# A change to a kernel

A Trainium2 kernel in raw Bass. Each change is traced through the code before it is run; then its result is given, and at the end why.

## The inputs

From the reference program:

~~~python
D_MODEL = 1024
BATCH = 1
SEQ = 256
DEPTH = 2
CHUNK = 64
N_A_LAYERS = DEPTH // 2
N_B_LAYERS = DEPTH - N_A_LAYERS
GMLP_BLOCK = 128
GMLP_WIDTH = D_MODEL
GMLP_GROUPS = 8
GMLP_GROUP_DIM = GMLP_WIDTH // GMLP_GROUPS
N_HEADS = 16
HEAD_DIM = D_MODEL // N_HEADS
LEFT_CHUNKS = 8
BAND = (LEFT_CHUNKS + 1) * CHUNK
PAD = LEFT_CHUNKS * CHUNK
REL_CLIP = 128
REL_SIZE = 2 * REL_CLIP + 1
D_FF = ((8 * D_MODEL // 3 + 127) // 128) * 128
CONV_WIDTH = 3
EPS = 1e-6
NEG_INF = -1e30
HEAD_DIM_2 = 64
N_HEADS_2 = D_MODEL // HEAD_DIM_2
FOX_HEADS = N_HEADS_2 // 2
SWA_HEADS = N_HEADS_2 - FOX_HEADS
SWA_KV_HEADS = max(1, SWA_HEADS // 4)
SWA_WINDOW = 128
Q_BLOCK = 128
DSA_HEADS = N_HEADS_2
DSA_KV_HEADS = max(1, DSA_HEADS // 4)
IDX_HEADS = 8
IDX_DIM = 64
DSA_TOPK_MAX = 256
D_FF_2 = 2816
N_EXPERTS = 8
TOP_K = 2
D_FF_EXPERT = 1408
ROPE_THETA = 10000.0
NORM_EPS = 1e-6
N_EVEN = (DEPTH + 1) // 2
N_ODD = DEPTH // 2
EVEN_IN = sum(EVEN_SPLITS)
ODD_IN = sum(ODD_SPLITS)
def setup_inputs(seed=0):
    out = dict(first_inputs(seed))
    for name, value in second_inputs(seed + 1).items():
        if name != "x":
            out[name + "_2"] = value
    return out
def setup_inputs(seed=0):
    import zlib
    import numpy as np
    out = dict(_drawn_inputs(seed))
    spreads = {}
    factors = {'a_v_norm_g': 3.639,
     'a_b_s': 3.695,
     'kv_norm_g': 4.077,
     'b_norm_g': 8.0,
     'f_conv_b': 3.828,
     'e_norm_mix_2': 3.711,
     'e_sinks_2': 6.449,
     'o_norm_mix_2': 3.004,
     'o_router_b_2': 20.397,
     'o_norm_ffn_2': 3.457}
    for name, (base, spread) in spreads.items():
        noise = np.random.default_rng([zlib.crc32(name.encode()), seed]).standard_normal(out[name].shape)
        drawn = base * np.exp(spread * noise) if base else spread * noise
        out[name] = __import__('jax').numpy.asarray(drawn.astype(out[name].dtype))
    for name, factor in factors.items():
        out[name] = (out[name] * factor).astype(out[name].dtype)
    return out
~~~

## The kernel

This version passes the check below. Parts that the changes do not touch are left out, as marked.

~~~python
from contextlib import ExitStack
import concourse.bass as bass
from concourse import mybir
F32 = mybir.dt.float32
F32R = mybir.dt.float32r
I32 = mybir.dt.int32
U32 = mybir.dt.uint32
ALU = mybir.AluOpType
ACT = mybir.ActivationFunctionType
AXX = mybir.AxisListType.X
P = 128
D = 1024
S = 256
NT = S // P
KT = D // P
DH = 64
NH = D // DH
FF = 2816
FK = FF // P
FE = 1408
NE = 8
W = 512
# ... lines 23 to 25 left out
AHEAD = 2
EXP = 18
EPS = 1e-6
NEG = -1e30
GONE = -3e38
E_IN = 2312
O_IN = 2120
E_ORDER = (3, 4, 0, 1, 2)
G_ORDER = (2, 3, 0, 1)
O_ORDER = (3, 4, 0, 1, 2)
# ... lines 36 to 50 left out
C_GA, C_GKV, C_GB, C_GF0, C_GF1, C_GEM, C_GEF, C_GOM, C_GOF = (KT * n for n in range(9))
C_CW = 9 * KT
C_CB = C_CW + 2 * 3 * 2 * FK
C_BS = C_CB + 2 * 2 * FK
C_AB = C_BS + KT
C_C = C_AB + 2 * 6 * KT
C_END = C_C + KT
# ... lines 58 to 61 left out
def slots_of(kt, w):
    if kt * w <= SLOT:
        return [kt]
    return ([kt % 4] if kt % 4 else []) + [4] * (kt // 4)
ADA = 24
class Plan:
    def __init__(self):
        self.width, self.kind, self.q, self.at, self.qat, self.ada = [], [], [], {}, {}, []
        self.nq = 0
        left = [ADA, ADA]
        def add(widths, layer=None, first=0):
            for i, w in enumerate(widths):
# ... lines 74 to 77 left out
                if layer is not None and i >= first and i % 2 and left[layer]:
# ... lines 79 to 83 left out
                    self.ada.append((len(self.kind) - 1, layer, n))
        def begin(name):
            self.at[name], self.qat[name] = len(self.kind), self.nq
        def proj(name, n, order=None, kt=KT, layer=None, first=0):
            begin(name)
# ... lines 89 to 97 stand in the diff
        proj("attn_out", D, layer=0)
        proj("up1", 2 * FF)
        proj("down1", D, kt=FK, layer=0)
        assert not left[0]
# ... lines 102 to 120 left out
    def up(self, name, k=1):
        self.n[name] = self.n.get(name, 0) + k
        return self(name)
# ... lines 124 to 134 left out
def build_program(nc, x_in, cols_in, rows_in, vg_in, fg1_in, fg_in, pos_in, ws_in, toep_in, rw_in, stream_in, out):
    PL = Plan()
    AT, QAT = PL.at, PL.qat
    ctx = ExitStack()
    with ctx:
# ... lines 140 to 142 left out
        def sem(name):
            if name not in sems:
                sems[name] = ctx.enter_context(nc.semaphore(name))
            return sems[name]
        h = sb("h", [P, NT, D])
        tok = sb("tok", [P, 3 * NT * D])
        xhi = sb("xhi", [P, KT, S], F32R)
        xlo = sb("xlo", [P, KT, S], F32R)
# ... lines 151 to 154 left out
        ident = sb("ident", [P, P])
        ones = sb("ones", [P, P])
# ... lines 157 to 159 left out
        cols = sb("cols", [P, C_END])
# ... lines 161 to 166 left out
        acc = sb("acc", [P, W])
        st = sb("st", [P, 64])
# ... lines 169 to 171 left out
        ps = ctx.enter_context(nc.psum_tensor("ps", [P, 8, 512], F32))
# ... lines 173 to 184 left out
        with nc.sbuf_tensor("ahi", [P, FK, S], F32R) as ahi, nc.sbuf_tensor("alo", [P, FK, S], F32R) as alo:
# ... lines 186 to 188 left out
        TA, TB, TC = (tok[:, n * NT * D:(n + 1) * NT * D].rearrange("p (t d) -> p t d", t=NT) for n in range(3))
        te = tok[:, 0:NT * E_W].rearrange("p (t d) -> p t d", t=NT)
        to = tok[:, 0:NT * O_IN].rearrange("p (t d) -> p t d", t=NT)
        xT_c = tok[:, 2 * NT * D:3 * NT * D].rearrange("p (k s) -> p k s", k=KT)
        ab = tok[:, 2048:3072].rearrange("p (t c) -> p t c", t=NT)
# ... lines 194 to 199 left out
        SM_C, PT_C = (sm_0, sm_1, two_of(tok[:, 0:768])), (two_of(tok[:, 1024:1792]), two_of(tok[:, 2048:2816]))
# ... lines 201 to 211 left out
        ws = lf[:, 0:1024].rearrange("p (g j) -> p g j", g=KT)
        wsT = lf[:, 1024:2048].rearrange("p (g i) -> p g i", g=KT)
        vg = lf[:, 2048:3072]
        xT_b = lf[:, 0:2048].rearrange("p (k s) -> p k s", k=KT)
# ... lines 216 to 242 left out
        CHUNKED = [head(half(qT, hh, hh // 2), half(kT, hh, hh // 2), TC[:, :, hh * DH:(hh + 1) * DH],
                        lambda t, hh=hh: bias[:, hh, S - (t + 1) * P:S], hh) for hh in range(NH)]
        EVEN = ([head(fqT[:, hh], fkT[:, hh], te[:, :, E_FV + hh * DH:E_FV + (hh + 1) * DH],
# ... lines 246 to 250 left out
        for units, bufs in ((CHUNKED, SM_C), (EVEN, SM_E), (ODD, SM_O)):
# ... lines 252 to 260 left out
        def _(sp):
            sp.dma_start(h[:, :, :], x_in.rearrange("o (t p) d -> p (o t) d", p=P)).then_inc(sem("x_landed"), 16)
            sp.dma_start(cols[:, :], cols_in).then_inc(sem("cols_landed"), 16)
            def load(s, i=None, src=None):
# ... lines 265 to 267 left out
                src = s if src is None else src
                at = stream_in[src, :, 0:w] if i is None else stream_in[bass.ds(i * EXP + src, 1), :, 0:w].rearrange("o p n -> p (o n)")
# ... lines 270 to 292 left out
            sp.dma_start(TC[:, 0, :], fg_in.to_broadcast([P, D])).then_inc(sem("fg_landed"), 16)
            for t in range(NT):
                sp.wait_ge(sem("y_ready"), t + 1)
                sp.dma_start(out[0, t * P:(t + 1) * P, :], TA[:, t, :]).then_inc(sem("stored"), 16)
            sp.wait_ge(sem("stored"), 16 * NT)
        @block.gpsimd
        def _(g):
            g.memset(ident[:, :], 0.0).then_inc(sem("pool"), 1)
            g.memset(ones[:, :], 1.0).then_inc(sem("pool"), 1)
# ... lines 302 to 315 left out
            g.wait_ge(sem("h_added"), 4)
            g.dma_start(bias, toep_in).then_inc(sem("toep_landed"), 16)
            g.wait_ge(sem("toep_landed"), 16)
            g.memset(bias[0:DH, :, P + DH:S], NEG).then_inc(sem("bias_ready"), 1)
        @block.tensor
        def _(pe):
# ... lines 322 to 329 left out
            def product(width, kt, xh, xl, tiles=NT, i=None, at_slot=None, early=False, mid=None, after=None):
                pr_ = chunk_n[0] % 2
                chunk_n[0] += 1
                if T.n.get("acc", 0) > 1:
                    pe.wait_ge(sem("acc_free"), T("acc", 1))
                k0 = 0
                parts = slots_of(kt, width)
                for j, n in enumerate(parts):
# ... lines 338 to 344 left out
                    for t in range(NT):
                        for k in range(n):
                            kk = k0 + k
                            last = mm3(ps[:, 2 * pr_ + t, 0:width], xh[:, kk, t * P:(t + 1) * P], xl[:, kk, t * P:(t + 1) * P],
# ... lines 349 to 369 stand in the diff
                        late()
                    while 2 * made[0] < k:
# ... lines 372 to 378 stand in the diff
                    if t and wait:
                        wait()
                    for k in range(4):
                        last = pe.transpose(trb(k // 2)[:, k % 2, t * P:(t + 1) * P], src[:, t, k * P:(k + 1) * P], ident[:, :])
                        if t and k % 2:
                            last.then_inc(sem("tr"), 1)
                            T.up("tr")
                for r in range(2):
                    pe.wait_ge(sem("tr_free"), T("tr", 1))
                    for t in range(NT):
                        for k in range(2):
                            kk = 4 + 2 * r + k
                            last = pe.transpose(trb(r)[:, k, t * P:(t + 1) * P], src[:, t, kk * P:(kk + 1) * P], ident[:, :])
                    last.then_inc(sem("tr"), 1)
                    T.up("tr")
            def rounds(srcs, first=0):
                for r in range(0, len(srcs), 2):
                    n = first + r // 2
                    if T.n.get("tr", 0) - (n > 0) > 0:
                        pe.wait_ge(sem("tr_free"), T("tr", 1 if n else 0))
                    for k in range(r, min(r + 2, len(srcs))):
                        for t in range(NT):
                            src = srcs[k](t)
                            last = pe.transpose(trb(n % 2)[0:src.shape[1], k - r, t * P:(t + 1) * P], src, ident[:, :])
                    last.then_inc(sem("tr"), 1)
                    T.up("tr")
            def norm_tail(src):
                pe.wait_ge(sem("xn"), T.up("xn"))
                tail(src, lambda: pe.wait_ge(sem("xn"), T.up("xn")))
            def x_ready():
                pe.wait_ge(sem("x_ready"), T.up("x_ready", 2))
                late_x[0] = True
            def transposes(n, i=None):
                pe.wait_ge(sem("tok_ready"), T.up("tok_ready"))
                pe.wait_ge(sem("tr_free"), T("tr"))
                for f in range(n):
                    for t in range(NT):
                        last = pe.transpose(ps[:, 6 + f // 2, (f % 2) * S + t * P:(f % 2) * S + (t + 1) * P],
# ... lines 417 to 430 stand in the diff
                    return
                if turned[0]:
                    pe.wait_ge(sem("ada_taken"), turned[0])
# ... lines 434 to 438 left out
            def broadcast_gates():
                pe.wait_ge(sem("gwide"), T.up("gwide"))
                pe.wait_ge(sem("acc_free"), T("acc"))
# ... lines 442 to 448 stand in the diff
                cols_made = turned_before(name)
                if cols_made:
                    pe.wait_ge(sem("ada_taken"), cols_made)
# ... lines 452 to 469 left out
                def values(p):
                    g = p // 2
                    if p % 2 == 0 and g >= 2:
                        pe.wait_ge(sem("att_o"), bg + g - 1)
                    pe.wait_ge(sem("att_c0"), b + p + 1)
                    pe.wait_ge(sem("att_c1"), b + p + 1)
                    for kk in range(NT):
                        for e in range(2):
                            o = ps[e * DH:(e + 1) * DH, 2 * (1 - sc) + g % 2, p % 2 * S + kk * P:(p % 2 + 1) * S]
                            m = pe.matmul(o, units[2 * p + e]["v"][:, kk, :], pT[p % 2][:, e, kk * S:kk * P + S],
                                          start=kk == 0, stop=kk == NT - 1)
                    m.then_inc(sem("att_pv"), 1)
# ... lines 482 to 490 left out
                def groups(j, k):
                    if j == 0:
                        pe.wait_ge(sem("att_o"), bg + 2)
# ... lines 494 to 531 stand in the diff
            proj(W, after=lambda j: two(TB, 2 + j))
            pe.wait_ge(sem("acc_free"), T("acc", 1))
            two(TA, 0)
            two(TA, 1)
            pe.wait_ge(sem("acc_free"), T("acc"))
# ... lines 537 to 545 stand in the diff
            pe.wait_ge(sem("gates_ready"), 1)
            width = [w for _, w in chunks_of(E_IN, E_ORDER)]
            te_of = lambda c, w=P: (lambda t: te[:, t, c:c + w])
            proj(width[0])
# ... lines 550 to 563 left out
            def fox_heads(j):
                if j == 0:
                    pe.wait_ge(sem("fox_ready"), 1)
                    pe.wait_ge(sem("acc_free"), T("acc"))
# ... lines 568 to 573 left out
            pe.wait_ge(sem("acc_free"), T("acc"))
# ... lines 575 to 582 left out
            width = [w for _, w in chunks_of(O_IN, O_ORDER)]
# ... lines 584 to 590 left out
            pe.wait_ge(sem("acc_free"), T("acc"))
            for u in range(16):
# ... lines 593 to 596 left out
                pe.matmul(ps[:, 2 + u % 4, 0:(t + 1) * P], iqT[r0:r0 + DH, ih // 2, t * P:(t + 1) * P],
                          ikT[r0:r0 + DH, 0:(t + 1) * P], start=True, stop=True).then_inc(sem("ix_psum"), 1)
# ... lines 599 to 605 left out
            pe.wait_ge(sem("acc_free"), T("acc"))
# ... lines 607 to 610 left out
            pe.wait_ge(sem("acc_free"), T("acc"))
# ... lines 612 to 660 left out
                    m.then_inc(sem("w_used"), 1)
# ... lines 662 to 681 left out
                    m.then_inc(sem("w_used"), 1)
# ... lines 683 to 703 left out
            pe.sem_inc(sem("w_used"), AHEAD)
# ... lines 705 to 732 left out
        def _(act):
            T = Tally()
            act.dma_start(ws, ws_in.rearrange("o g i j -> i (o g) j")).then_inc(sem("ws_landed"), 16)
            act.dma_start(gates[:, 0, :], fg1_in.to_broadcast([P, D])).then_inc(sem("fg1_landed"), 16)
            act.dma_start(vg, vg_in.to_broadcast([P, D])).then_inc(sem("consts_landed"), 16)
# ... lines 738 to 743 left out
            def split(n, i=None, per=0):
                while pos[0] < min(n, top[0]):
                    q = pos[0]
                    pos[0] += 1
                    s = PL.s_of[q]
                    w = PL.width[s]
                    act.wait_ge(sem(f"landed{s % RAW}"), 16 * (s // RAW + 1) if i is None else i * (16 * (EXP // RAW)) + 16 * (s // RAW + 1))
# ... lines 751 to 769 stand in the diff
                    if scale is None:
                        act.activation(dst[:, 2 * r:2 * r + 2, :], trb(r % 2), ACT.Copy).then_inc(sem("tr_free"), 1)
                        continue
                    for j in range(2):
                        k = 2 * r + j
                        kw = {} if shift is None else dict(bias=shift[:, k:k + 1])
                        m = act.activation(dst[:, k, :], trb(r % 2)[:, j, :], ACT.Identity, scale=scale[:, k:k + 1], **kw)
                    m.then_inc(sem("tr_free"), 1)
            def copies(dsts, scale=1.0, first=0):
                for r, d in enumerate(dsts, first):
                    act.wait_ge(sem("tr"), T.up("tr"))
                    src = trb(r % 2)[0:d.shape[0], 0:d.shape[1], :]
                    act.activation(d, src, ACT.Copy, scale=scale).then_inc(sem("tr_free"), 1)
            chunk_n = [0]
            def next_pair(w=W):
                chunk_n[0] += 1
                return pair((chunk_n[0] - 1) % 2, w)
            def chunk(slots=2):
# ... lines 788 to 793 stand in the diff
                if heads:
                    src = src.rearrange("p t (h d) -> p t h d", h=heads)
                act.activation(dst, src, func, scale=scale).then_inc(sem("acc_free"), 1)
            def residual(kt=KT):
                for _ in range(2):
                    used[0] += len(slots_of(kt, W))
# ... lines 800 to 805 stand in the diff
                cb = C_CB + layer * 2 * FK
                def evac(first=False):
# ... lines 808 to 814 stand in the diff
                    for f in range(4):
                        c = (f % 2) + (f // 2) * FK + 2 * j
                        sc, bi = cols[:, cw + 4 * FK + c:cw + 4 * FK + c + 1], cols[:, cb + c:cb + c + 1]
                        m = act.activation(conv[:, f, :], ps[:, 6 + f // 2, (f % 2) * S:(f % 2 + 1) * S], ACT.Identity,
                                           scale=sc, bias=bi)
# ... lines 820 to 823 left out
                evac(first=True)
                for j in range(n - 1):
                    evac()
# ... lines 827 to 833 stand in the diff
                    act.wait_ge(sem("sg_used"), T("sg_used"))
                act.activation(sg[:, :, 0:m], next_pair(2 * m)[:, :, m:2 * m], ACT.Silu).then_inc(sem("silu"), 1)
                T.up("sg_used")
            def gated_ffn():
                n = FK // 2
                for j in range(n):
                    evac_gated(256)
                residual(FK)
                T.up("tr", n)
            def attention(units, pT):
# ... lines 844 to 856 left out
                def copy(p):
# ... lines 858 to 860 left out
                    act.activation(pT[p % 2][:, 1, :], ps[:, 7, 0:3 * P], ACT.Copy).then_inc(sem("att_c1"), 1)
                def hi(g):
                    act.wait_ge(sem("att_pv"), b + 2 * g + 2)
                    act.activation(xhi[:, 2 * g:2 * g + 2, :], ps[:, 2 * (1 - sc) + g % 2, :].rearrange("p (k s) -> p k s", k=2),
                                   ACT.Copy).then_inc(sem("att_oh"), 1)
# ... lines 866 to 873 left out
                split(used[0] + SPL)
                hi(3)
                T.up("att", n)
# ... lines 877 to 893 stand in the diff
                    act.wait_ge(sem("angle"), 1)
                    for table, k in ((sinT, 1), (cosT, 3)):
# ... lines 896 to 926 stand in the diff
                act.activation(gates[:, :, :].rearrange("p m (n c) -> p (m n) c", c=W), ps[:, 0:4, :], ACT.Copy)\
                    .then_inc(sem("gates_ready"), 1)
            act.wait_ge(sem("h_normed"), NT)
            stats(h, False)
# ... lines 931 to 936 left out
            act.activation(lgf[:, 1], lgf[:, 2], ACT.Exp, scale=-1.0).then_inc(sem("lgf_act"), 1)
# ... lines 938 to 960 left out
            for n, (c, w) in enumerate(chunks_of(O_IN, O_ORDER)):
                take(to[:, :, c:c + w], w=w)
                if n == 1:
                    act.wait_ge(sem("rope_done"), 2)
                    act.activation(ikd[:, :, 0, :], to[:, :, 2048:2112], ACT.Copy)
                    act.activation(ikd[:, :, 1, :], to[:, :, 2048:2112], ACT.Copy).then_inc(sem("kd_ready"), 1)
# ... lines 967 to 989 left out
            def take_gathered(between=lambda: None):
                for b in range(2):
# ... lines 992 to 994 left out
                    for k in range(4):
                        kk = 4 * b + k
                        m = act.activation(xg[:, kk, :], ps[:, 5 + 2 * b, k * P:(k + 1) * P], ACT.Identity,
                                           scale=scl2[:, 1, 1, kk:kk + 1], bias=shf2[:, 1, 1, kk:kk + 1])
# ... lines 999 to 1003 left out
                act.wait_ge(sem("w_used"), i * EXP + used[0])
# ... lines 1005 to 1018 left out
                act.wait_ge(sem("w_used"), i * EXP + used[0])
# ... lines 1020 to 1064 left out
        def _(dve):
# ... lines 1066 to 1068 left out
            def link(ins):
                ins.then_inc(sem("dve"), 1)
                dve.wait_ge(sem("dve"), T.up("dve"))
            top = [QAT["end"]]
            seen = [0]
            def split(n, i=None, per=0):
                while pos[0] < min(n, top[0]):
                    q = pos[0]
                    pos[0] += 1
                    s = PL.s_of[q]
                    w = PL.width[s]
                    dve.wait_ge(sem("hi_done"), q + 1 if i is None else i * per + (q + 1))
                    dve.tensor_tensor(wlo[:, q % SPL, 0:w], raw[:, s % RAW, 0:w], whi[:, q % SPL, 0:w].bitcast(F32),
                                      ALU.subtract).then_inc(sem("lo_done"), 1)
                    if s + 1 < len(PL.kind) and PL.kind[s + 1] == "a":
                        modulate(s + 1)
            def modulate(s):
                _, layer, n = PL.ada[seen[0]]
# ... lines 1087 to 1113 left out
            def ada_cols(g):
                layer, c = divmod(g, ADA // 2)
# ... lines 1116 to 1118 left out
                dst = (shf2, scl2, gcol)[kind][:, layer, part, half:half + 4]
                m = dve.tensor_tensor(dst, ps[:, 4, 0:4], cols[:, b0:b0 + 4], ALU.add)
                if kind == 1:
                    link(m)
                    g0 = (C_GEM, C_GEF, C_GOM, C_GOF)[2 * layer + part] + half
                    m = dve.scalar_tensor_tensor(dst, dst, 1.0, cols[:, g0:g0 + 4], ALU.add, ALU.mult)
                m.then_inc(sem("ada_taken"), 1)
            def chunk(wait=True, slots=2):
                used[0] += slots
# ... lines 1128 to 1137 stand in the diff
                    if gain is None:
                        m = dve.tensor_scalar(dst[:, t, :], src[:, t, :], st[:, 6 + t:7 + t], None, ALU.mult)
# ... lines 1140 to 1147 stand in the diff
                    x = src[:, 2 * r:2 * r + 2, :]
                    link(dve.tensor_copy(xhi[:, 2 * r:2 * r + 2, :], x))
                    dve.tensor_tensor(xlo[:, 2 * r:2 * r + 2, :], x, xhi[:, 2 * r:2 * r + 2, :].bitcast(F32), ALU.subtract)\
                        .then_inc(sem("x_ready"), 1)
            chunk_n = [0]
            def next_pair():
                chunk_n[0] += 1
                return (chunk_n[0] - 1) % 2
            def skip(n, slots=2):
                for _ in range(n):
                    chunk(wait=False, slots=slots)
                    next_pair()
            def add_h(pr_, n, t, gate=None):
                hs = h[:, t, n * W:(n + 1) * W]
                if gate is None:
                    return dve.tensor_tensor(hs, ps[:, 2 * pr_ + t, :], hs, ALU.add)
# ... lines 1164 to 1170 stand in the diff
                for t in range(NT):
                    m = add_h(pr_, 0, t, gate)
# ... lines 1173 to 1178 stand in the diff
                        dve.wait_ge(sem("t0_done"), T.up("t0_done"))
                    else:
                        dve.wait_ge(sem("w_used"), used[0])
                    add_h(pr_, 1, t, gate).then_inc(sem("h_added"), 1)
# ... lines 1183 to 1188 stand in the diff
                def convolve(j):
                    dve.wait_ge(sem("conv_a"), T.up("conv_a"))
                    for tap, d in ((1, 1), (0, 2)):
                        for f in range(4):
                            c = cw + tap * 2 * FK + (f % 2) + (f // 2) * FK + 2 * j
                            o = conv[:, f, d:S]
                            src = ps[:, 6 + f // 2, (f % 2) * S:(f % 2 + 1) * S - d]
# ... lines 1196 to 1212 left out
                def evac():
                    chunk(wait=False)
                    next_pair()
                    dve.wait_ge(sem("tok_ready"), T.up("tok_ready"))
                    dve.sem_inc(sem("acc_free"), 1)
                    T.up("acc")
                evac()
                for j in range(n - 1):
                    evac()
# ... lines 1222 to 1228 stand in the diff
                hi, lo = ahi[:, 2 * j:2 * j + f, :], alo[:, 2 * j:2 * j + f, :]
                link(dve.tensor_copy(hi, src))
                dve.tensor_tensor(lo, src, hi.bitcast(F32), ALU.subtract).then_inc(sem("a_ready"), 1)
                dve.wait_ge(sem("a_ready"), T.up("a_ready"))
                dve.sem_inc(sem("tr_free"), 1)
            def multiply(m, first=False):
                chunk(wait=False)
# ... lines 1236 to 1239 left out
                dve.tensor_tensor(ab[:, :, 0:m], pair(pr_, m), sg[:, :, 0:m], ALU.mult).then_inc(sem("tok_ready"), 1)
                dve.wait_ge(sem("tok_ready"), T.up("tok_ready"))
                dve.sem_inc(sem("acc_free"), 1)
                dve.sem_inc(sem("sg_used"), 1)
                T.up("acc")
            def gated_ffn(gate):
                n = FK // 2
                multiply(256, first=True)
                for j in range(n - 1):
                    multiply(256)
                    turn_in(j, 2)
                split(used[0] + SPL)
                turn_in(n - 1, 2)
                residual(gate, kt=FK)
            def widen_gates(layer):
                take_cols((layer + 1) * (ADA // 2))
                dve.wait_ge(sem("ada_taken"), (layer + 1) * (ADA // 2))
                g = gcol[:, layer, :, :].rearrange("p m k -> p (m k)").unsqueeze(2).to_broadcast([P, 2 * KT, P])
                dve.tensor_copy(gwide, g).then_inc(sem("gwide"), 1)
            def attention(units, name, sm, pT):
# ... lines 1260 to 1263 left out
                def mask(p):
# ... lines 1265 to 1267 left out
                    for u in (2 * p, 2 * p + 1):
                        first = st[:, 8 + u:9 + u] if units is EVEN and u >= 8 else -GONE
                        for t in range(NT):
                            m = dve.tensor_tensor_reduce(units[u]["sm"][:, parts(t)], ps[:, (4 if p % 2 else 2 * sc) + u % 2, parts(t)],
                                                         units[u]["mask"](t), -1.0, first, ALU.add, ALU.min, neg_max(u, t))
# ... lines 1273 to 1283 left out
                def copy(p):
# ... lines 1285 to 1287 left out
                    dve.tensor_copy(pT[p % 2][:, 0, :], ps[:, 6, 0:3 * P]).then_inc(sem("att_c0"), 1)
# ... lines 1289 to 1306 left out
            def rope(v, heads, t, rt=rt):
# ... lines 1308 to 1312 left out
                dve.tensor_tensor(r[0], x1, cb, ALU.mult)
                dve.tensor_tensor(r[1], x2, sb_, ALU.mult)
                dve.tensor_tensor(r[2], x2, cb, ALU.mult)
                link(dve.tensor_tensor(r[3], x1, sb_, ALU.mult))
# ... lines 1317 to 1327 stand in the diff
            NF = DH // 2
            link(dve.tensor_copy(st[:, 24:26], posi[:, :]))
            for t in range(NT):
                m = dve.tensor_scalar(rot[:, 0, t * NF:(t + 1) * NF], rows[:, R_IF:R_IF + NF], st[:, 24 + t:25 + t], None, ALU.mult)
            link(m)
            for k, quarter in ((1, 0.0), (3, 0.25)):
# ... lines 1334 to 1336 left out
                link(dve.scalar_tensor_tensor(rot[:, k, :], rot[:, 2, :], -TWO_PI_B, rot[:, k, :], ALU.mult, ALU.add))
                link(dve.scalar_tensor_tensor(rot[:, k, :], rot[:, 2, :], -TWO_PI_C, rot[:, k, :], ALU.mult, ALU.add))
                link(dve.tensor_scalar(rot[:, k, :], rot[:, k, :], quarter * 2 * PI, 3.1415925, ALU.add, ALU.min))
                m = dve.tensor_scalar(rot[:, k, :], rot[:, k, :], -3.1415925, None, ALU.max)
# ... lines 1341 to 1379 stand in the diff
            widen_gates(0)
            tail(xT_c)
            skip(2)
            T.up("acc", 2)
            dve.wait_ge(sem("acc_free"), T("acc"))
# ... lines 1385 to 1389 left out
            dve.tensor_scalar(lgf[:, 2], lgf[:, 1], 1.0, None, ALU.add).then_inc(sem("lgf"), 1)
# ... lines 1391 to 1404 left out
            dve.tensor_scalar(of_head(E_FK, DH + 1), cum, -1.0, None, ALU.mult).then_inc(sem("fox_ready"), 1)
# ... lines 1406 to 1419 left out
            dve.wait_ge(sem("acc_free"), T("acc"))
# ... lines 1421 to 1425 left out
            def rotate(first, heads):
                dve.wait_ge(sem("acc_free"), T.up("acc"))
# ... lines 1428 to 1452 left out
            for n in range(TOPK // 8):
                src = score if n == 0 else left
# ... lines 1455 to 1531 left out
            def product(j, i):
                m = 256 if j < 5 else P
                used[0] += 2
                split(used[0] + AHEAD, i, EXP)
                dve.wait_ge(sem("x_silu"), T.up("x_silu"))
                dve.tensor_tensor(abx[:, j % 2, 0:m], ps[:, (2, 0, 1)[j % 3], 0:m], sgx[:, 0:m], ALU.mult).then_inc(sem("x_tok"), 1)
# ... lines 1538 to 1615 left out
                dve.tensor_tensor(h[:, t, :], macc[:, t, :], h[:, t, :], ALU.add).then_inc(sem("h_added"), 1)
# ... lines 1617 to 1628 left out
    def proj(w, order=None):
        kt = w.shape[0] // P
        blocks = w.reshape(kt, P, -1)
        for c, n in chunks_of(w.shape[1], order):
            k0 = 0
            for m in slots_of(kt, n):
                put(blocks[k0:k0 + m, :, c:c + n])
                k0 += m
    def side_by_side(up, gate, width=256):
# ... lines 1638 to 1662 left out
    for s, layer, n in pl.ada:
# ... lines 1664 to 1675 left out
    cols = np.concatenate([by_feature(v) for v in (
        a["a_norm_g"], a["kv_norm_g"], a["b_norm_g"], a["f_norm_g"][0], a["f_norm_g"][1],
        a["e_norm_mix_2"], a["e_norm_ffn_2"], a["o_norm_mix_2"], a["o_norm_ffn_2"],
        a["f_conv_w"], a["f_conv_b"], a["a_b_s"], a["e_ada_b_2"], a["o_ada_b_2"], a["c_2"])], axis=1)
# ... lines 1680 to 1695 left out
~~~

## The check

Each version is built for the chip and then run in the instruction-level simulator with its race detector on. The run must end, and the outputs must be finite and agree with the reference within bounds. A version can fail by a data race, a semaphore race, a deadlock, NaN or inf, wrong values, a read of memory that it has not written, or a refusal by the build. The simulator fills memory that was never written with NaN and refuses most reads of bytes that still belong to an earlier tile.

## Change 1, to the kernel above

~~~diff
--- before.py
+++ after.py
@@ -89,9 +89,9 @@
             add([k * w for _, w in chunks_of(n, order) for k in slots_of(kt, w)], layer, first)
         def expert():
             add([SLOT] * 10 + [SLOT // 2] * 2 + [SLOT] * 5 + [SLOT // 2])
-        proj("gmlp_in", 2 * D, G_ORDER, layer=0, first=4)
+        proj("gmlp_in", 2 * D, G_ORDER)
         proj("gmlp_out", D, layer=0)
-        proj("up0", 2 * FF)
+        proj("up0", 2 * FF, layer=0, first=18)
         proj("down0", D, kt=FK, layer=0)
         proj("kv", 2 * D, layer=0)
         proj("q", D, layer=0)
@@ -349,21 +349,21 @@
                                        wh[:, k, :], wl[:, k, :], kk == 0, kk == kt - 1)
                         if early and j == len(parts) - 1 and t == 0:
                             last.then_inc(sem("t0_done"), 1)
-                        if mid is not None and j == 0 and t == 0:
-                            mid()
+                        if mid is not None and t == 0:
+                            mid(j)
                     last.then_inc(sem("w_used"), 1)
                     ada_turn(PL.s_of[q] + 1)
                     if after is not None:
                         after(j)
                     k0 += n
                 T.up("acc")
-            def proj(width, early=False, after=None):
+            def proj(width, early=False, mid=None, after=None):
                 def second_half(j, k):
                     if k > 4 and late_x[0]:
                         pe.wait_ge(sem("x_ready"), T.up("x_ready", 2))
                         late_x[0] = False
-                product(width, KT, xhi, xlo, at_slot=second_half, early=early, after=after)
-            def down(kt, late):
+                product(width, KT, xhi, xlo, at_slot=second_half, early=early, mid=mid, after=after)
+            def down(kt, late, after=None):
                 made = [0]
                 def hidden_ready(j, k):
                     if j == 2:
@@ -372,7 +372,7 @@
                         made[0] += 1
                         pe.wait_ge(sem("a_ready"), T.up("a_ready"))
                 product(W, kt, ahi, alo, at_slot=hidden_ready)
-                product(W, kt, ahi, alo, early=True)
+                product(W, kt, ahi, alo, early=True, after=after)
             def tail(src, wait=None):
                 pe.wait_ge(sem("tr_free"), T("tr"))
                 for t in range(NT):
@@ -417,14 +417,30 @@
                                             ab[:, t, f * P:(f + 1) * P], ident[:, :])
                 last.then_inc(sem("tr"), 1)
                 T.up("tr")
-            def gated_ffn(n_tr):
+            block_of = lambda src, k: (lambda t: src[:, t, k * P:(k + 1) * P])
+            two = lambda src, r: rounds([block_of(src, 2 * r), block_of(src, 2 * r + 1)], first=r)
+            def lead(slots):
+                def after(j):
+                    if j == slots - 2:
+                        pe.wait_ge(sem("acc_free"), T("acc"))
+                        two(h, 0)
+                        two(h, 1)
+                return after
+            def rest(n):
+                def mid(j):
+                    if j == 0:
+                        pe.wait_ge(sem("h_added"), NT * n)
+                        two(h, 2)
+                        two(h, 3)
+                return mid
+            def gated_ffn(n_tr, mid=None, after=None):
                 n = FK // 2
                 x_ready()
                 for j in range(n):
-                    proj(W)
+                    proj(W, mid=None if j else mid)
                     if j:
                         transposes(n_tr)
-                down(FK, lambda: transposes(n_tr))
+                down(FK, lambda: transposes(n_tr), after)
             turned = [0]
             def ada_turn(s):
                 if (s, turned[0] // (ADA // 2), 2 * (turned[0] % (ADA // 2)) + 1) not in PL.ada:
@@ -442,7 +458,7 @@
                 for m_ in range(2 * KT):
                     m = pe.matmul(ps[:, m_ // 4, m_ % 4 * P:(m_ % 4 + 1) * P], gwide[:, m_, :], ident[:, :], start=True, stop=True)
                 m.then_inc(sem("gates_psum"), 1)
-            def attention(units, name, sm, pT):
+            def attention(units, name, sm, pT, after=None):
                 n = len(units) // 2
                 b, bg = T.n.get("att", 0), T.n.get("att", 0) // 2
                 sc = chunk_n[0] % 2
@@ -494,38 +510,43 @@
                         pe.wait_ge(sem("att_m"), 2 * (b + n))
                     else:
                         pe.wait_ge(sem("att_o"), bg + 4)
-                product(W, KT, xhi, xlo, at_slot=groups, mid=lambda: values(n - 1))
-                product(W, KT, xhi, xlo, early=True)
+                product(W, KT, xhi, xlo, at_slot=groups, mid=lambda j: None if j else values(n - 1))
+                product(W, KT, xhi, xlo, early=True, after=after)
             pe.wait_ge(sem("consts"), 1)
+            pe.wait_ge(sem("x_landed"), 16)
+            tail(h)
+            x_ready()
+            proj(W)
             pe.wait_ge(sem("ws_landed"), 16)
             for g in range(KT):
-                m = pe.transpose(ps[:, g // 4, (g % 4) * P:(g % 4 + 1) * P], ws[:, g, :], ident[:, :])
+                m = pe.transpose(ps[:, 4 + g // 4, (g % 4) * P:(g % 4 + 1) * P], ws[:, g, :], ident[:, :])
             m.then_inc(sem("wsT_psum"), 1)
-            norm_tail(TA)
+            proj(W)
+            proj(W)
+            def spatial(j):
+                if j == 0:
+                    pe.wait_ge(sem("vn_ready"), NT)
+                    pe.wait_ge(sem("wsT_ready"), 2)
+                    pe.wait_ge(sem("acc_free"), 3)
+                    for g in range(KT):
+                        pe.matmul(ps[:, (0, 1, 4, 5)[g // 2], (g % 2) * S:(g % 2 + 1) * S].rearrange("p (t c) -> p t c", t=NT),
+                                  wsT[:, g, :], TB[:, :, g * P:(g + 1) * P], start=True, stop=True).then_inc(sem("spatial"), 1)
+            def gated(r, at):
+                def mid(j):
+                    if j == at:
+                        pe.wait_ge(sem("gz_ready"), 2 * r + 4)
+                        two(TA, r)
+                        two(TA, r + 1)
+                return mid
+            proj(W, mid=gated(0, 1), after=spatial)
             x_ready()
-            pe.wait_ge(sem("wsT_ready"), 1)
-            for c in range(4):
-                proj(W)
-            pe.wait_ge(sem("vn_ready"), NT)
-            pe.wait_ge(sem("wsT_ready"), 2)
-            pe.wait_ge(sem("acc_free"), 4)
-            for g in range(KT):
-                pe.matmul(ps[:, g // 2, (g % 2) * S:(g % 2 + 1) * S].rearrange("p (t c) -> p t c", t=NT),
-                          wsT[:, g, :], TB[:, :, g * P:(g + 1) * P], start=True, stop=True).then_inc(sem("spatial"), 1)
-            pe.wait_ge(sem("gz_ready"), KT)
-            tail(TA)
+            proj(W, mid=gated(2, 0))
+            proj(W, early=True, after=lead(2))
+            gated_ffn(4, rest(1), lead(6))
             x_ready()
-            for c in range(2):
-                proj(W, early=c)
-            norm_tail(TA)
-            gated_ffn(4)
-            norm_tail(TA)
-            x_ready()
-            block_of = lambda src, k: (lambda t: src[:, t, k * P:(k + 1) * P])
-            two = lambda src, r: rounds([block_of(src, 2 * r), block_of(src, 2 * r + 1)], first=r)
-            proj(W, after=lambda j: two(TA, 0) if j == 1 else None)
-            proj(W, after=lambda j: two(TA, 1 + j))
-            proj(W, after=lambda j: two(TA, 3) if j == 0 else None)
+            proj(W, mid=rest(2), after=lambda j: two(h, 0) if j == 1 else None)
+            proj(W, after=lambda j: two(h, 1 + j))
+            proj(W, after=lambda j: two(h, 3) if j == 0 else None)
             proj(W)
             x_ready()
             proj(W, after=lambda j: two(TB, j))
@@ -537,9 +558,8 @@
             two(TA, 2)
             two(TA, 3)
             pe.wait_ge(sem("tr_free"), T("tr"))
-            attention(CHUNKED, "attn_out", SM_C, PT_C)
-            norm_tail(TA)
-            gated_ffn(4)
+            attention(CHUNKED, "attn_out", SM_C, PT_C, lead(2))
+            gated_ffn(4, rest(3))
             norm_tail(TA)
             broadcast_gates()
             x_ready()
@@ -751,19 +771,19 @@
                     if q >= SPL:
                         act.wait_ge(sem("w_used"), q - SPL + 1 if i is None else i * per + (q - SPL + 1))
                     act.activation(whi[:, q % SPL, 0:w], raw[:, s % RAW, 0:w], ACT.Copy).then_inc(sem("hi_done"), 1)
-            def stats(src, added=True):
-                act.activation(st[:, 26:27], ones[:, 0:1], ACT.Sqrt)
+            def squares(src, added=True):
                 for t in range(NT):
                     if added:
                         act.wait_ge(sem("h_added"), T.up("h_added"))
-                    if t:
-                        act.wait_ge(sem("sq"), T("sq"))
-                    T.up("sq")
-                    act.activation(ps[:, 6:8, :], src[:, t, :].rearrange("p (a b) -> p a b", a=2),
-                                   ACT.Square, accum_out=st[:, t:t + 1]).then_inc(sem("sq"), 1)
+                    act.activation(TA[:, t, :], src[:, t, :], ACT.Square, accum_out=st[:, t:t + 1]).then_inc(sem("sq"), 1)
+            def roots():
                 for t in range(NT):
                     act.wait_ge(sem("ms"), T.up("ms"))
                     act.activation(st[:, 4 + t:5 + t], st[:, 2 + t:3 + t], ACT.Sqrt).then_inc(sem("rms"), 1)
+            def stats(src, added=True):
+                act.activation(st[:, 26:27], ones[:, 0:1], ACT.Sqrt)
+                squares(src, added)
+                roots()
             def tail(dst, scale=None, shift=None, rounds=range(4)):
                 for r in rounds:
                     act.wait_ge(sem("tr"), T.up("tr"))
@@ -788,6 +808,13 @@
                 used[0] += slots
                 split(used[0] + AHEAD)
                 act.wait_ge(sem("w_used"), used[0])
+            def by_tile(dst, src, func):
+                for t in range(NT):
+                    m = act.activation(dst[:, t], src[:, t], func, scale=st[:, 6 + t:7 + t])
+                return m
+            def take_scaled(dst, func=ACT.Copy):
+                chunk()
+                by_tile(dst, next_pair(), func).then_inc(sem("acc_free"), 1)
             def take(dst, func=ACT.Copy, w=W, scale=1.0, heads=None):
                 chunk(len(slots_of(KT, w)))
                 src = next_pair(w)
@@ -800,6 +827,21 @@
                     split(used[0] + AHEAD)
                     next_pair()
                 T.up("acc", 2)
+            def residual_then(gain, kt=KT):
+                used[0] += len(slots_of(kt, W))
+                split(used[0] + AHEAD)
+                next_pair()
+                used[0] += len(slots_of(kt, W))
+                split(used[0] + 1)
+                next_pair()
+                tail(xT_c, gain, rounds=(0, 1))
+                split(used[0] + 2)
+                T.up("acc", 2)
+                squares(h)
+                tail(xT_c, gain, rounds=(2, 3))
+                act.activation(st[:, 26:27], ones[:, 0:1], ACT.Sqrt)
+                roots()
+                act.wait_ge(sem("rinv"), T.up("rinv", NT))
             def conv_ffn(layer):
                 n = FK // 2
                 cw = C_CW + layer * 3 * 2 * FK
@@ -808,7 +850,7 @@
                     chunk()
                     if not first:
                         act.wait_ge(sem("tr"), T("tr", -1))
-                    act.activation(ab, next_pair(), ACT.Copy).then_inc(sem("tok_ready"), 1)
+                    by_tile(ab, next_pair(), ACT.Copy).then_inc(sem("tok_ready"), 1)
                 def convolve(j):
                     act.wait_ge(sem("tr"), T.up("tr"))
                     act.wait_ge(sem("conv_used"), T("conv_used"))
@@ -827,7 +869,6 @@
                     convolve(j)
                 split(used[0] + SPL)
                 convolve(n - 1)
-                residual(FK)
             def evac_gated(m):
                 chunk()
                 if T.n.get("sg_used", 0):
@@ -877,17 +918,22 @@
             T.up("conv_used")
             act.wait_ge(sem("consts"), 1)
             act.wait_ge(sem("x_landed"), 16)
+            act.wait_ge(sem("cols_landed"), 16)
+            tail(xT_c, cols[:, C_GA:C_GA + KT], rounds=(0, 1))
+            split(2)
+            tail(xT_c, cols[:, C_GA:C_GA + KT], rounds=(2, 3))
             stats(h, False)
-            split(2)
-            act.wait_ge(sem("wsT_psum"), 1)
-            act.activation(wsT.rearrange("p (b g) i -> p b (g i)", b=2), ps[:, 0:2, :], ACT.Copy).then_inc(sem("wsT_ready"), 1)
-            act.wait_ge(sem("cols_landed"), 16)
-            tail(xT_c, cols[:, C_GA:C_GA + KT])
+            act.wait_ge(sem("rinv"), T.up("rinv", NT))
             for n in range(4):
                 dst = (TB if n < 2 else TA)[:, :, (n % 2) * W:(n % 2 + 1) * W]
-                take(dst, ACT.Gelu_apprx_tanh)
+                if n == 3:
+                    split(used[0] + 2 + AHEAD)
+                    tail(xT_c, rounds=(0, 1))
+                take_scaled(dst, ACT.Gelu_apprx_tanh)
                 T.up("acc")
                 if n == 0:
+                    act.wait_ge(sem("wsT_psum"), 1)
+                    act.activation(wsT.rearrange("p (b g) i -> p b (g i)", b=2), ps[:, 4:6, :], ACT.Copy).then_inc(sem("wsT_ready"), 1)
                     act.activation(cs[:, :], cols[:, C_C:C_C + KT], ACT.Silu).then_inc(sem("cs"), 1)
                 if n == 1:
                     act.wait_ge(sem("consts_landed"), 16 * 4)
@@ -896,31 +942,27 @@
                         act.activation(table[:, :, :].rearrange("p t f -> p (t f)"), rot[:, k, :], ACT.Sin).then_inc(sem("tables"), 1)
                     act.wait_ge(sem("acc_free"), 2)
                     stats(TB, False)
-            tail(xT_c)
-            residual()
-            stats(h)
-            tail(xT_c, cols[:, C_GF0:C_GF0 + KT])
+            tail(xT_c, rounds=(2, 3))
+            residual_then(cols[:, C_GF0:C_GF0 + KT])
             conv_ffn(0)
-            stats(h)
-            tail(xT_c, cols[:, C_GKV:C_GKV + KT])
-            take(TB[:, :, 0:W])
+            residual_then(cols[:, C_GKV:C_GKV + KT], FK)
+            take_scaled(TB[:, :, 0:W])
             tail(xT_b, cols[:, C_GB:C_GB + KT], rounds=(0, 1))
-            take(TB[:, :, W:D])
+            take_scaled(TB[:, :, W:D])
             tail(xT_b, cols[:, C_GB:C_GB + KT], rounds=(2, 3))
-            take(TC[:, :, 0:W])
-            take(TC[:, :, W:D])
+            take_scaled(TC[:, :, 0:W])
+            take_scaled(TC[:, :, W:D])
             split(used[0] + AHEAD + 1)
             copies([kT[:, 2 * r:2 * r + 2, :] for r in range(2)])
-            take(TA[:, :, 0:W])
+            take_scaled(TA[:, :, 0:W])
             split(used[0] + AHEAD + 1)
             copies([kT[:, 2 * r:2 * r + 2, :] for r in range(2, 4)], first=2)
-            take(TA[:, :, W:D])
+            take_scaled(TA[:, :, W:D])
             copies([qT[:, 2 * r:2 * r + 2, :] for r in range(4)], scale=DH ** -0.5)
             attention(CHUNKED, PT_C)
-            residual()
-            stats(h)
-            tail(xT_c, cols[:, C_GF1:C_GF1 + KT])
+            residual_then(cols[:, C_GF1:C_GF1 + KT])
             conv_ffn(1)
+            residual(FK)
             stats(h)
             def take_gates():
                 act.wait_ge(sem("gates_psum"), T.up("gates_psum"))
@@ -1128,10 +1170,16 @@
                 split(used[0] + AHEAD)
                 if wait:
                     dve.wait_ge(sem("w_used"), used[0])
-            def normalise(src, dst, gain=None, name="xn"):
+            def moments():
                 for t in range(NT):
                     dve.wait_ge(sem("sq"), T.up("sq"))
                     dve.tensor_scalar(st[:, 2 + t:3 + t], st[:, t:t + 1], 1.0 / D, EPS, ALU.mult, ALU.add).then_inc(sem("ms"), 1)
+            def inverses():
+                for t in range(NT):
+                    dve.wait_ge(sem("rms"), T.up("rms"))
+                    dve.reciprocal(st[:, 6 + t:7 + t], st[:, 4 + t:5 + t]).then_inc(sem("rinv"), 1)
+            def normalise(src, dst, gain=None, name="xn"):
+                moments()
                 for t in range(NT):
                     dve.wait_ge(sem("rms"), T.up("rms"))
                     link(dve.reciprocal(st[:, 6 + t:7 + t], st[:, 4 + t:5 + t]))
@@ -1140,8 +1188,8 @@
                     else:
                         m = dve.scalar_tensor_tensor(dst[:, t, :], src[:, t, :], st[:, 6 + t:7 + t], gain, ALU.mult, ALU.mult)
                     m.then_inc(sem(name), 1)
-            def tail(src):
-                for r in range(4):
+            def tail(src, rounds=range(4)):
+                for r in rounds:
                     if used[0] and r % 2 == 0:
                         dve.wait_ge(sem("w_used"), used[0] - 1 + r // 2)
                     dve.wait_ge(sem("tr_free"), T.up("tr"))
@@ -1164,7 +1212,7 @@
                 tmp = TB[:, t, n * W:(n + 1) * W]
                 link(dve.tensor_tensor(tmp, ps[:, 2 * pr_ + t, :], gates[:, gate, n * W:(n + 1) * W], ALU.mult))
                 return dve.tensor_tensor(hs, tmp, hs, ALU.add)
-            def residual(gate=None, kt=KT):
+            def residual(gate=None, kt=KT, lead=False):
                 slots = len(slots_of(kt, W))
                 chunk(slots=slots)
                 pr_ = next_pair()
@@ -1173,6 +1221,8 @@
                 m.then_inc(sem("acc_free"), 1)
                 used[0] += slots
                 split(used[0] + 1)
+                if lead:
+                    tail(xT_c, (0, 1))
                 pr_ = next_pair()
                 for t in range(NT):
                     if t == 0:
@@ -1183,6 +1233,12 @@
                 T.up("acc", 2)
                 dve.wait_ge(sem("h_added"), T.up("h_added", NT))
                 dve.sem_inc(sem("acc_free"), 1)
+            def residual_then(kt=KT):
+                residual(kt=kt, lead=True)
+                split(used[0] + 2)
+                moments()
+                tail(xT_c, (2, 3))
+                inverses()
             def conv_ffn(layer):
                 n = FK // 2
                 cw = C_CW + layer * 3 * 2 * FK
@@ -1222,7 +1278,6 @@
                     convolve(j)
                 split(used[0] + SPL)
                 convolve(n - 1)
-                residual(kt=FK)
             def turn_in(j, f):
                 dve.wait_ge(sem("tr"), T.up("tr"))
                 src = trb(0)[:, 0:f, :]
@@ -1317,11 +1372,11 @@
                 dve.tensor_tensor(x1, r[0], r[1], ALU.subtract)
                 link(dve.tensor_tensor(x2, r[2], r[3], ALU.add))
             dve.sem_inc(sem("conv_used"), 1)
-            normalise(h, TA)
+            tail(xT_c, (0, 1))
             split(2)
-            dve.wait_ge(sem("wsT_ready"), 1)
-            dve.memset(wsT[DH:P, :, 0:DH], 0.0).then_inc(sem("wsT_ready"), 1)
-            tail(xT_c)
+            tail(xT_c, (2, 3))
+            moments()
+            inverses()
             skip(1)
             dve.wait_ge(sem("cols_landed"), 16)
             dve.wait_ge(sem("consts_landed"), 16 * 4)
@@ -1341,39 +1396,50 @@
                 if k == 1:
                     link(m)
             m.then_inc(sem("angle"), 1)
+            dve.wait_ge(sem("wsT_ready"), 1)
+            dve.memset(wsT[DH:P, :, 0:DH], 0.0).then_inc(sem("wsT_ready"), 1)
             dve.tensor_scalar(st[:, 16:24], rows[:, R_SK:R_SK + 8], -1.0, None, ALU.mult)
             dve.wait_ge(sem("pool"), 5)
             link(dve.tensor_copy(iota[:, :], iotai[:, :]))
             skip(1)
             normalise(TB, TB, vg, "vn_ready")
             skip(1)
-            skip(1)
+            used[0] += 2
+            next_pair()
+            split(used[0] + 1)
+            def gate_tokens(groups):
+                for g in groups:
+                    dve.wait_ge(sem("spatial"), g // 2 * 2 + 2)
+                    u = TA[:, :, g * P:(g + 1) * P]
+                    s_ = ps[:, (0, 1, 4, 5)[g // 2], (g % 2) * S:(g % 2 + 1) * S].rearrange("p (t c) -> p t c", t=NT)
+                    dve.scalar_tensor_tensor(u, s_, cols[:, C_BS + g:C_BS + g + 1], u, ALU.add, ALU.mult).then_inc(sem("gz_ready"), 1)
+            dve.wait_ge(sem("acc_free"), 3)
+            gate_tokens(range(4))
+            split(used[0] + AHEAD)
+            tail(xT_c, (0, 1))
             T.up("acc", 4)
             dve.wait_ge(sem("acc_free"), 4)
-            for g in range(KT):
-                dve.wait_ge(sem("spatial"), g // 2 * 2 + 2)
-                u = TA[:, :, g * P:(g + 1) * P]
-                s_ = ps[:, g // 2, (g % 2) * S:(g % 2 + 1) * S].rearrange("p (t c) -> p t c", t=NT)
-                dve.scalar_tensor_tensor(u, s_, cols[:, C_BS + g:C_BS + g + 1], u, ALU.add, ALU.mult).then_inc(sem("gz_ready"), 1)
-            tail(xT_c)
-            residual()
-            normalise(h, TA)
-            tail(xT_c)
+            gate_tokens(range(4, 8))
+            tail(xT_c, (2, 3))
+            residual_then()
             conv_ffn(0)
-            normalise(h, TA)
-            tail(xT_c)
-            skip(4)
+            residual_then(FK)
+            skip(3)
+            used[0] += 2
+            next_pair()
+            split(used[0] + 1)
+            tail(xT_b, (0, 1))
+            split(used[0] + 2)
+            tail(xT_b, (2, 3))
             T.up("acc", 4)
-            tail(xT_b)
             skip(2)
             T.up("acc", 2)
             T.up("tr", 8)
             dve.wait_ge(sem("bias_ready"), 1)
             attention(CHUNKED, "attn_out", SM_C, PT_C)
-            residual()
-            normalise(h, TA)
-            tail(xT_c)
+            residual_then()
             conv_ffn(1)
+            residual(kt=FK)
             dve.wait_ge(sem("fg1_landed"), 16)
             normalise(h, h, gates[:, 0, :], "h_normed")
             normalise(h, TA)
~~~

### Trace

1. Hunks in order.
   - Plan: two ada slots move from `gmlp_in` (`first=4`) to `up0` (`first=18`).
   - `product`/`proj`/`down`: `mid(j)` runs at t == 0 of every slot; `mid` and `after` are passed through.
   - PE `lead`/`rest`/`gated_ffn`: raw `h` is transposed into trb banks; semaphores `acc_free`, `h_added`, `tr`, `tr_free`.
   - PE `attention`: `after` on the last product.
   - PE start: `tail(h)`, wsT transposes into banks 4 and 5, spatial products into banks 0, 1, 4, 5, and `gated`.
   - ACT `stats` is split into `squares` (scratch in TA instead of PSUM banks 6 and 7) and `roots`.
   - ACT `by_tile`, `take_scaled`, `residual_then`: new reads of `st[:, 6:8]`, new semaphore `rinv`.
   - ACT conv FFN and main sequence: scaled evacuations.
   - DVE `moments`, `inverses`, `tail(rounds)`, `residual(lead)`, `residual_then`, and the matching main sequence.

2. Plan count. `gmlp_in` has 4 chunks of 2 slots; odd i >= 4 gives 5 and 7, so 2. `up0` has 5632/512 = 11 chunks, 22 slots; odd i >= 18 gives 19 and 21, so 2. The total of 24 for layer 0 is kept, and `assert not left[0]` still holds.

3. Does bank 4 collide between spatial and ada? `ada_cols` reads `ps[:, 4, 0:4]`. The first ada slots are now in `gmlp_out` after slot 1, and a turn is taken only at the odd member of a pair. Spatial groups 4 to 7 lie in banks 4 and 5. `proj(W, mid=gated(2, 0))` waits `gz_ready` 2*2+4 = 8 in slot 0, so DVE has read both banks before any ada matmul. The wsT copy out of banks 4 and 5 precedes the spatial writes by `wsT_ready` 2. Closed.

4. Start-up. PE `tail(h)` waits `x_landed`, makes `tr` 1 and 2, then needs `tr_free` 1 and 2. ACT `tail(... rounds=(0, 1))` supplies these. DVE `tail(xT_c, (0, 1))` has `used[0]` = 0, so no `w_used` wait, and gives `x_ready` 2. Both engines `split(2)`, and rounds 2, 3 give `x_ready` 4, which PE needs at slot 1. No cycle.

5. First scale. ACT `stats(h, False)` squares into TA and waits `ms`; DVE `moments()` then `inverses()` write `st[:, 6]` and `st[:, 7]` with 1/rms(h); ACT waits `rinv` 2. Trip n = 0 has `used` = 2, waits `w_used` 2, reads `st[:, 6 + t]` and writes TB[:, :, 0:512]. The write precedes this read. Trip n = 1 is the same with `used` = 4.

6. Who else writes `st[:, 6:8]` while trips n = 2 and n = 3 still need it? The loop `for n in range(4)` calls `take_scaled(dst, ACT.Gelu_apprx_tanh)` in all four trips. Its `by_tile` has `scale=st[:, 6 + t:7 + t]`. At the end of n = 1, ACT runs `stats(TB, False)`. DVE answers with `normalise(TB, TB, vg, "vn_ready")`, whose body is `moments()` and then `link(dve.reciprocal(st[:, 6 + t:7 + t], st[:, 4 + t:5 + t]))`. These are the same two columns, now receiving 1/rms of the gelu output v. The old code used `take` without a scale there, so the overwrite harmed nothing.

7. Is the n = 2 read ordered against that write? ACT after its last `rms` increment runs `chunk()`: `used` = 6, `split(8)`, `wait_ge(w_used, 6)`.
   - `split` waits on `landed` and on `w_used` at most 8 - SPL.
   - `w_used` 6 ends PE's third `proj` (slots 4 and 5). It needs `lo_done` 6, which DVE gives in the `skip(1)` before `normalise`, by `split(6)`.
   - That third `proj` waits `acc_free` 1 and has no wait on `vn_ready`. `vn_ready` is waited in `spatial`, inside the fourth `proj`.
   - DVE for its part waits `rms` 3 and 4, which ACT raises before the n = 2 evacuation. Nothing tells DVE that the n = 2 evacuation has read `st[:, 6]`.

   So ACT reads `st[:, 6:7]` and `st[:, 7:8]` in n = 2 while DVE's reciprocals of those columns are only bounded below by `rms`. No chain orders them in either direction. The Trainium skill says each engine has its own instruction stream and synchronizes only through semaphores. This is a data race in SBUF.

8. Trip n = 3: ACT first runs `tail(xT_c, rounds=(0, 1))`, which waits for `tr` from `gated(0, 1)`. PE reaches that after `spatial`, which waited `vn_ready` 2. The read is therefore ordered after the overwrite, and u columns 512 to 1023 are scaled by v's inverse rms instead of h's. The output would be finite and wrong on any schedule, even with a lucky n = 2.

9. Remaining places: `lead`. In the second product of a residual, `T("acc")` counts the first product, so PE waits for h columns 0 to 511 to be added, then transposes blocks 0 to 3. DVE raises `acc_free` before its own `tail(xT_c, (0, 1))`. That tail waits `w_used` at `used[0] - 1`, the slot after which `xhi` chunks 0 to 3 are unused. Closed.

10. `rest`. `h_added >= NT * n` in slot 0 of the next proj; PE gets there with `x_ready` 2 and the weights of `split(used[0] + 1)`. ACT raises `sq` in `squares(h)` before `tail(2, 3)`, so DVE `moments()` returns and its tail follows. ACT `roots()` needs only `ms`; DVE `inverses()` needs `rms`. No cycle.

11. TA scratch. After chunked attention, `squares(h)` overwrites TA, which holds one sm and one pT buffer. It waits `h_added`, which follows PE's output product, itself behind all values matmuls in PE order. Closed. In the conv FFNs, `ab` lies at `tok[:, 2048:3072]`, inside TB, so TA scratch does not touch it.

12. Later scaled takes. The scales made by `residual_then` in conv FFN 0, kv and q are read by ACT before the next `sq` that lets DVE rewrite `st[:, 6:8]`. Only the gmlp stage interposes another normalisation between the inverse and its last use.

13. Weighing. The fault of steps 6 and 7 is met early, in the first projection stage: a DVE write and an ACT read of `st[:, 6:8]` are unordered in the program itself, on every run. The wrong scale of step 8 is certain too, but shows only when outputs are compared, after the race detector has had its say. The forecast is a data race.

Verdict before the run: it fails with a data race (chance of passing: 4 in 100).

### Result

The version failed with a data race.

~~~text
RaceCondition: Single-core race (core 0)
READ(st) without proper synchronization with prior op WRITE(st) which is DVE instruction #41, but this READ is only synchronized with DVE instructions through #40.
Prior Instruction I-8938 : DVE Reciprocal wait:S[rms]>=3 out=[dt.float32@st_set+6:[[64, 128], [1, 1]]] in=[dt.float32@st_set+4:[[64, 128], [1, 1]]]  update:S[dve]++1
Current Instruction I-7112 : ACT Activation wait:S[w_used]>=6 out=[dt.float32@tok_set:[[6144, 128], [1, 512]]] in=[dt.float32@ps_set:[[4096, 128], [1, 512]], 0, dt.float32@st_set+6:[[64, 128], [1, 1]], 0] func=ActivationFunctionType.Gelu_apprx_tanh 
~~~

## Trying a fix

Steps 6 and 7 found it. The prior write, DVE #41 waiting `rms` 3, is the reciprocal into `st` column 6 for TB; the unsynchronized read is ACT's `Gelu_apprx_tanh` at `w_used` 6, trip n = 2. Giving v its own columns also cures step 8; waiting would not.

~~~diff
--- before.py
+++ after.py
@@ -1179,13 +1179,14 @@
                     dve.wait_ge(sem("rms"), T.up("rms"))
                     dve.reciprocal(st[:, 6 + t:7 + t], st[:, 4 + t:5 + t]).then_inc(sem("rinv"), 1)
-            def normalise(src, dst, gain=None, name="xn"):
+            def normalise(src, dst, gain=None, name="xn", at=6):
                 moments()
                 for t in range(NT):
                     dve.wait_ge(sem("rms"), T.up("rms"))
-                    link(dve.reciprocal(st[:, 6 + t:7 + t], st[:, 4 + t:5 + t]))
+                    inv = st[:, at + t:at + t + 1]
+                    link(dve.reciprocal(inv, st[:, 4 + t:5 + t]))
                     if gain is None:
-                        m = dve.tensor_scalar(dst[:, t, :], src[:, t, :], st[:, 6 + t:7 + t], None, ALU.mult)
+                        m = dve.tensor_scalar(dst[:, t, :], src[:, t, :], inv, None, ALU.mult)
                     else:
-                        m = dve.scalar_tensor_tensor(dst[:, t, :], src[:, t, :], st[:, 6 + t:7 + t], gain, ALU.mult, ALU.mult)
+                        m = dve.scalar_tensor_tensor(dst[:, t, :], src[:, t, :], inv, gain, ALU.mult, ALU.mult)
                     m.then_inc(sem(name), 1)
             def tail(src, rounds=range(4)):
@@ -1403,5 +1404,5 @@
             link(dve.tensor_copy(iota[:, :], iotai[:, :]))
             skip(1)
-            normalise(TB, TB, vg, "vn_ready")
+            normalise(TB, TB, vg, "vn_ready", at=4)
             skip(1)
             used[0] += 2
~~~

The v reciprocal now replaces its own root in `st` columns 4 and 5, so columns 6 and 7 keep h's inverses through n = 3. DVE enters after `rms`; ACT next writes columns 4 and 5 after a later `ms`, behind DVE's reads. No column, semaphore or count is added. The main risk is another fault, hidden so far, in the reordered tails or in the TA scratch; passing is somewhat more likely than not. Chance of passing: 66 in 100.

The patched version passed the check.

The pass confirms that both faults, the race and step 8's wrong scale, are gone in the simulator; the patched version was not run on a chip. The patch cures the fault and gives up no overlap. The try's "its own columns" is inexact: v's inverses go into columns 4 and 5, which hold the roots of every normalisation. Other `normalise` calls still write columns 6 and 7; the printed lines show no deferred read left there to mend.

## Why change 1 failed

An inverse that another engine reads later must outlive its last deferred read, so two things are needed: no other value in its columns until then, and a chain from that read to the next write of them. The change supplied neither, since `normalise` kept the columns that `take_scaled` had begun to read.

Before the change, `take` used only its constant scale of 1.0 there; in the printed lines DVE alone used the columns, in its linked sequence.

A chip would be harmed: trip n = 3 waits for `tr` behind `vn_ready`, so by the code it always uses v's scale. The Trainium skill also says engines synchronize only through semaphores.

The trace in hindsight. The forecast was right: step 6 found the shared columns and step 7 decided it.

Step 8's wrong scale in trip n = 3 comes from the code and its failure was not run; the patched version lacks it, since v's reciprocals leave columns 6 and 7 alone. Step 2's kept total of 24 rested on left-out lines; the build reaching a run shows the assert held. The patched version, which differs only in where v's inverses go, settles in the simulator the doubts of steps 3, 4, 9, 10 and 11. It settles step 12 there too, for `inverses()` and for the other `normalise` calls alike, since those still write columns 6 and 7.

To carry over. When a normalisation scale is deferred from the input to a later evacuation on another engine, follow its scratch columns to the last deferred read, check that nothing else writes them before then, and check that the next write is ordered after that read.
